# A change to a kernel

A Trainium2 kernel in raw Bass. Each change is traced through the code before it is run; then its result is given, and at the end why.

## The inputs

From the reference program:

~~~python
D_MODEL = 1024
BATCH = 1
SEQ = 1024
DEPTH = 1
RWKV_HEADS = 8
RWKV_HEAD_DIM = 64
RWKV_WIDTH = RWKV_HEADS * RWKV_HEAD_DIM
DECAY_LORA = 64
AAA_LORA = 64
MV_LORA = 32
GATE_LORA = 128
GN_EPS = 64e-5
SG_GROUPS = 8
SG_GROUP_DIM = 64
SG_WIDTH = SG_GROUPS * SG_GROUP_DIM
SG_CHUNK = 128
RWKV_COLS = 3 * RWKV_WIDTH + DECAY_LORA + AAA_LORA + GATE_LORA
SG_COLS = 2 * SG_WIDTH
GATE_COLS = 2 * D_MODEL
IN_COLS = RWKV_COLS + SG_COLS + GATE_COLS
N_EXPERTS = 16
N_EXPERT_GROUPS = 4
EXPERTS_PER_GROUP = N_EXPERTS // N_EXPERT_GROUPS
TOP_K = 2
D_FF_EXPERT = 512
MOE_BLOCK = 128
LN_EPS = 1e-5
DEEPNORM_ALPHA = (2 * DEPTH) ** 0.25
DEEPNORM_BETA = (8 * DEPTH) ** -0.25
kernel_name = 'hybrid_rwkv7_spatialgate_grouped_moe_deepnorm'
_drawn_inputs = setup_inputs
def setup_inputs(seed: int = 0) -> dict:
    key = jax.random.key(seed)
    ks = iter(jax.random.split(key, 40))
    def nrm(shape, scale):
        return jax.random.normal(next(ks), shape, jnp.float32) * scale
    def unif(shape, lo, hi):
        return jax.random.uniform(next(ks), shape, jnp.float32, lo, hi)
    L, D, W, S = DEPTH, D_MODEL, RWKV_WIDTH, SG_WIDTH
    return {
        'x': nrm((BATCH, SEQ, D), 1.0),
        'c': nrm((BATCH, D), 1.0),
        'w_mod': nrm((L, D, 6 * D), 0.5 * D ** -0.5),
        'b_mod': nrm((L, 6 * D), 0.01),
        'w_in': nrm((L, D, IN_COLS), D ** -0.5),
        'rwkv_mu': unif((L, RWKV_COLS), 0.0, 1.0),
        'w0': unif((L, W), -5.0, 0.0),
        'w2': nrm((L, DECAY_LORA, W), 0.5 * DECAY_LORA ** -0.5),
        'a0': nrm((L, W), 0.1),
        'a2': nrm((L, AAA_LORA, W), AAA_LORA ** -0.5),
        'g2': nrm((L, GATE_LORA, W), GATE_LORA ** -0.5),
        'k_k': 0.85 + nrm((L, W), 0.05),
        'k_a': 1.0 + nrm((L, W), 0.05),
        'r_k': nrm((L, RWKV_HEADS, RWKV_HEAD_DIM), 0.1),
        'gn_g': 1.0 + nrm((L, W), 0.05),
        'gn_b': nrm((L, W), 0.01),
        'vm0': nrm((L - 1, W), 0.1),
        'vm1': nrm((L - 1, W, MV_LORA), W ** -0.5),
        'vm2': nrm((L - 1, MV_LORA, W), MV_LORA ** -0.5),
        'sg_ln_g': 1.0 + nrm((L, S), 0.05),
        'sg_ln_b': nrm((L, S), 0.01),
        'w_s': nrm((L, SG_GROUPS, SG_CHUNK, SG_CHUNK), SG_CHUNK ** -0.5),
        'b_s': 1.0 + nrm((L, SG_GROUPS, SG_CHUNK), 0.05),
        'w_branch_a': nrm((L, W, D), W ** -0.5),
        'w_branch_b': nrm((L, S, D), S ** -0.5),
        'w_out': nrm((L, D, D), DEEPNORM_BETA * D ** -0.5),
        'ln1_g': 1.0 + nrm((L, D), 0.05),
        'ln1_b': nrm((L, D), 0.01),
        'router_w': nrm((D, N_EXPERTS), D ** -0.5),
        'router_b': nrm((N_EXPERTS,), 0.01),
        'e_gate': nrm((L, N_EXPERTS, D, D_FF_EXPERT), D ** -0.5),
        'e_up': nrm((L, N_EXPERTS, D, D_FF_EXPERT), D ** -0.5),
        'e_down': nrm((L, N_EXPERTS, D_FF_EXPERT, D), DEEPNORM_BETA * D_FF_EXPERT ** -0.5),
        'ln2_g': 1.0 + nrm((L, D), 0.05),
        'ln2_b': nrm((L, D), 0.01),
    }
def setup_inputs(seed=0):
    import zlib
    import numpy as np
    out = dict(_drawn_inputs(seed))
    spreads = {}
    factors = {'a0': 2.75,
     'gn_b': 4.354,
     'sg_ln_g': 2.706,
     'sg_ln_b': 14.574,
     'ln2_b': 5.709,
     'gn_g': 3.354}
    for name, (base, spread) in spreads.items():
        noise = np.random.default_rng([zlib.crc32(name.encode()), seed]).standard_normal(out[name].shape)
        drawn = base * np.exp(spread * noise) if base else spread * noise
        out[name] = __import__('jax').numpy.asarray(drawn.astype(out[name].dtype))
    for name, factor in factors.items():
        out[name] = (out[name] * factor).astype(out[name].dtype)
    return out
~~~

## The kernel

This version passes the check below. Parts that the changes do not touch are left out, as marked.

~~~python
from contextlib import ExitStack
import numpy as np
import concourse.bass as bass
from concourse import mybir
F32 = mybir.dt.float32
F32R = mybir.dt.float32r
I32 = mybir.dt.int32
U32 = mybir.dt.uint32
ALU = mybir.AluOpType
ACT = mybir.ActivationFunctionType
AX = mybir.AxisListType
ds = bass.ds
P = 128
D = 1024
T = 1024
KC = D // P
NT = T // P
W = 512
NP = W // P
C = 64
NC = T // C
E = 16
# ... lines 23 to 27 left out
ALPHA = 2.0 ** 0.25
# ... lines 29 to 44 left out
Z_V, Z_U, Z_GATE = 14, 18, 22
# ... lines 46 to 72 left out
def build(nc, a, out):
# ... lines 74 to 78 left out
    n2_d = nc.dram_tensor("n2_scratch", (T, D), F32, kind="Internal").ap()
    slot_d = nc.dram_tensor("slot_scratch", ((NB + 2) * P, 1), I32, kind="Internal").ap()
    ys_d = nc.dram_tensor("ys_scratch", ((NB + 1) * P, D), F32, kind="Internal").ap()
    with ExitStack() as top:
        sems = {}
        def sem(name):
            if name not in sems:
                sems[name] = nc.alloc_semaphore(name=name)
            return sems[name]
        def phase_ends(keep=()):
            nc.clear_and_free_semaphores([x for n, x in sems.items() if n not in keep])
            for n in [n for n in sems if n not in keep]:
                del sems[n]
            nc.all_engine_barrier()
        def tiles(stack):
            def sb(name, shape, dt=F32):
                return stack.enter_context(nc.sbuf_tensor(name, shape, dt))
            return sb
        sb = tiles(top)
        ps = top.enter_context(nc.psum_tensor("ps", [P, 8, 512], F32))
# ... lines 99 to 105 left out
        def row(name):
            s, n = ROWS[name]
            return a["rows"][s:s + n].partition_broadcast(P)
        def bank(b, n=512):
            return ps[:, b, 0:n]
        def banks(b):
            return ps[:, b:b + 2, :].rearrange("p a n -> p (a n)")
        with ExitStack() as mixer:
            msb = tiles(mixer)
            gate1b = msb("gate1b", [P, D])
# ... lines 116 to 144 stand in the diff
            with ExitStack() as e:
                env["weights"] = expert_weights(tiles(e), env)
                with ExitStack() as s:
                    route(tiles(s), env, logits, dest, wts, bounds, slot_d)
                    phase_ends(keep=[n for n in sems if n.startswith("e_w")])
                with ExitStack() as s:
                    run_experts(tiles(s), env, bounds, slot_d, n2_d, ys_d, gate2_d)
                    phase_ends()
            with ExitStack() as s:
                combine(tiles(s), env, rt, x1_d, dest, wts, ys_d, out)
                phase_ends()
def project_and_gate(sb, env, yb_d, gate2_d):
    nc, a, ps, k, col, row, bank, banks, sem = (env[n] for n in ("nc", "a", "ps", "k", "col", "row", "bank", "banks", "sem"))
    modc, hT, ring, gate1b = env["modc"], env["hT"], env["ring"], env["gate1b"]
    rt, at, bt, kt, vt = (env[n] for n in ("rt", "at", "bt", "kt", "vt"))
    xs, xn = kt[:, 0:2, :], kt[:, 2:4, :]
    gateb, gate2b = vt[:, 0, :], vt[:, 1, :]
    vg = rt[:].rearrange("p q (a n) -> p (q a) n", n=W)
    u, yb = at[:, 0:2, :], bt[:, 0:2, :]
    macc = [x.rearrange("p a t -> p (a t)") for x in (at[:, 2:4, :], kt[:, 0:2, :], bt[:, 2:4, :])]
    stats = sb("stats", [P, NT, 2, 6])
    mv = sb("mv", [P, NT, 2])
    cond = sb("cond", [P, KC])
    mod_w = sb("mod_w", [P, 3, 2 * D])
# ... lines 169 to 175 left out
    consts_in, x_in, x_norm, x_turned = sem("consts_in"), [sem("x_in0"), sem("x_in1")], sem("x_norm"), sem("x_turned")
    x_stats, x_rstd, h_evac, h_ready = sem("x_stats"), sem("x_rstd"), sem("h_evac"), sem("h_ready")
    w_in_slot = [sem(f"w_slot{i}") for i in range(4)]
    mod_slot = [sem(f"mod_slot{i}") for i in range(3)]
    cond_ready, mod_acc, mod_mm, mod_ready = sem("cond_ready"), sem("mod_acc"), sem("mod_mm"), sem("mod_ready")
    v_mm, v_gelu, v_var, v_rstd, v_norm, v_scaled = (sem(n) for n in ("v_mm", "v_gelu", "v_var", "v_rstd", "v_norm", "v_scaled"))
    u_mm, u_gelu, s_mm, s_read, yb_ready = (sem(n) for n in ("u_mm", "u_gelu", "s_mm", "s_read", "yb_ready"))
    yb_out, dve_chain, pool_chain, gate2_out = [sem("yb_out0"), sem("yb_out1")], sem("dve_chain0"), sem("pool_chain0"), sem("gate2_out")
    rows_in = sem("rows_in")
# ... lines 185 to 187 left out
    with nc.Block() as block:
        @block.sync
        def _(sp):
# ... lines 191 to 193 left out
            def load_mod(n):
                if n >= 3:
                    sp.wait_ge(mod_acc, n - 2)
                j, kc = divmod(n, KC)
                sp.dma_start(mod_w[:, n % 3, :], a["w_mod"][kc * P:(kc + 1) * P, j * 2 * D:(j + 1) * 2 * D]).then_inc(mod_slot[n % 3], 16)
            for n in range(KC):
                load_mod(n)
            for n, g in enumerate((Z_V, Z_V + 2, Z_U, Z_U + 2)):
# ... lines 202 to 207 stand in the diff
        @block.scalar
        def _(act):
            for i in range(NT):
                if i >= 2:
                    act.wait_ge(x_norm, i - 1)
                act.dma_start(xs[:, i % 2, :], a["x"][i * P:(i + 1) * P, :]).then_inc(x_in[i % 2], 16)
                if i == 0:
                    act.dma_start(gateb, row("gate1")).then_inc(rows_in, 16)
                    act.dma_start(gate2b, row("gate2")).then_inc(rows_in, 16)
# ... lines 217 to 225 left out
                if i >= 1:
                    act.wait_ge(x_turned, i)
                    act.copy(hT[:, :, (i - 1) * P:i * P], banks(2 * ((i - 1) % 2)).rearrange("p (k t) -> p k t", k=KC)).then_inc(h_evac, 1)
            act.wait_ge(x_turned, NT)
            act.copy(hT[:, :, (NT - 1) * P:], banks(2 * ((NT - 1) % 2)).rearrange("p (k t) -> p k t", k=KC)).then_inc(h_evac, 1)
            act.wait_ge(mod_ready, 1)
            act.wait_ge(h_evac, NT)
            for kc in range(1, KC, 2):
                act.activation(hT[:, kc, :], hT[:, kc, :], ACT.Identity, bias=modc[:, 0, kc:kc + 1], scale=modc[:, 1, kc:kc + 1]).then_inc(h_ready, 1)
            for i in range(NT):
                act.wait_ge(v_mm, i + 1)
                act.activation(vg[:, i, :], bank(i % 4), ACT.Gelu_apprx_tanh).then_inc(v_gelu, 1)
            for p in range(NP):
                if p >= 2:
                    act.wait_ge(yb_ready, p - 1)
                for h in range(2):
                    act.wait_ge(u_mm, 2 * p + h + 1)
                    act.activation(u[:, p % 2, h * 512:(h + 1) * 512], bank((2 * p + h) % 4), ACT.Gelu_apprx_tanh).then_inc(u_gelu, 1)
                if p == 0:
                    act.wait_ge(v_var, 1)
                    act.activation(vmv[:, :, 1:2], vmv[:, :, 1:2], ACT.Sqrt).then_inc(v_rstd, 1)
            for p in range(NP):
                act.wait_ge(yb_ready, p + 1)
                act.dma_start(yb_d[p], yb[:, p % 2, :]).then_inc(yb_out[p % 2], 16)
            act.wait_ge(mod_ready, 2)
            act.dma_start(gate2_d, gate2b).then_inc(gate2_out, 16)
        @block.vector
        def _(dve):
# ... lines 254 to 258 left out
            def mod_row(n):
                j, kc = divmod(n, KC)
                dve.wait_ge(mod_slot[n % 3], 16 * (n // 3 + 1))
                if kc == 0:
                    dve.tensor_scalar(macc[j], mod_w[:, n % 3, :], cond[:, kc:kc + 1], None, ALU.mult).then_inc(mod_acc, 1)
                else:
                    dve.wait_ge(mod_acc, n)
                    dve.scalar_tensor_tensor(out=macc[j], in0=mod_w[:, n % 3, :], scalar=cond[:, kc:kc + 1], in1=macc[j],
                                             op0=ALU.mult, op1=ALU.add).then_inc(mod_acc, 1)
            def mod_column(i, name, plus, src):
                return dve.scalar_tensor_tensor(out=modc[:, i, :], in0=src, scalar=plus,
                                                in1=env["cols"][:, COLS[name][0]:COLS[name][0] + KC], op0=ALU.add, op1=ALU.add)
# ... lines 271 to 284 left out
            dve.wait_ge(mod_mm, 1)
            mod_column(0, "shift1", 0.0, ps[:, 4, 0:KC])
            mod_column(1, "scale1", 1.0, ps[:, 4, KC:2 * KC]).then_inc(mod_ready, 1)
            dve.wait_ge(mod_ready, 1)
            dve.wait_ge(h_evac, NT)
            for kc in range(0, KC, 2):
                dve.tensor_scalar(hT[:, kc, :], hT[:, kc, :], modc[:, 1, kc:kc + 1], modc[:, 0, kc:kc + 1], ALU.mult, ALU.add).then_inc(h_ready, 1)
            for i in range(NT):
# ... lines 293 to 296 left out
                mod_row(KC + i)
# ... lines 298 to 303 left out
            for i in range(NT):
# ... lines 305 to 310 stand in the diff
                    dve.wait_ge(yb_out[p % 2], 16)
                dve.wait_ge(rows_in, 112)
                dve.tensor_tensor(yb[:, p % 2, :].rearrange("p (n t) -> p n t", t=P), banks(4 + 2 * (p % 2)).rearrange("p (n t) -> p n t", t=P),
                                  bsb[:, p, :].unsqueeze(1).to_broadcast([P, NT, P]), ALU.add).then_inc(s_read, 1)
# ... lines 315 to 326 stand in the diff
            pool.wait_ge(consts_in, 48)
# ... lines 328 to 334 left out
        def _(pe):
# ... lines 336 to 344 left out
            def mod_columns(j, at_, b, c0):
                for c in range(KC):
                    ins = pe.matmul(ps[:, b, c0 + c:c0 + c + 1], macc[j][:, at_ + c * P:at_ + (c + 1) * P], k["ones"][:, 0:1], start=True, stop=True)
                return ins
            def mod_row(j, at_, b):
                for h in range(2):
                    ins = pe.matmul(bank(b + h), k["ones"], macc[j][:, at_ + h * 512:at_ + (h + 1) * 512], start=True, stop=True)
                return ins
            pe.wait_ge(mod_acc, KC)
            mod_columns(0, 0, 4, 0)
            mod_columns(0, D, 4, KC).then_inc(mod_mm, 1)
# ... lines 356 to 359 left out
            for i in range(NT):
                if i >= 4:
                    pe.wait_ge(v_gelu, i - 3)
                for half in range(2):
                    for kc in range(KC):
                        ins = pe.matmul(ps[:, i % 4, half * 256:half * 256 + 256], hT[:, kc, i * P:(i + 1) * P], z_w[half][:, :, kc, :],
                                        start=(kc == 0), stop=(kc == KC - 1))
                ins.then_inc(v_mm, 1)
            def mix(p):
                pe.wait_ge(v_scaled, NT)
# ... lines 370 to 377 stand in the diff
                        ins = pe.matmul(ps[64 * h:64 * h + 64, 4 + 2 * (p % 2) + i // 4, (i % 4) * P:(i % 4 + 1) * P],
                                        vg[:, i, 64 * g:64 * g + 64], wst[:, g, :], start=True, stop=True)
                ins.then_inc(s_mm, 1)
            for p in range(NP):
                n = 2 + p // 2
                weights_here(pe, n)
                for h in range(2):
                    m = 2 * p + h
                    pe.wait_ge(v_gelu, NT)
                    if m >= 4:
                        pe.wait_ge(u_gelu, m - 3)
# ... lines 389 to 403 stand in the diff
    reset = sb("reset", [P, T])
    zraw = sb("zraw", [P, 2, T + 1])
    dz = sb("dz", [P, T])
    wa = sb("wa", [P, T])
# ... lines 408 to 419 left out
    S = {n: sem(n) for n in names}
    w_slot = [sem(f"p_w_slot{i}") for i in range(3)]
    g_out, b_out = sem("p_g_out"), sem("p_b_out")
    NZ = 14
    dst_of = [None, None] + [t for p in range(NP) for t in ((rt, p), (kt, p), (vt, p))]
    with nc.Block() as block:
        @block.sync
        def _(sp):
            sp.dma_start(reset[:], a["chunk_start"]).then_inc(S["p_reset_in"], 16)
# ... lines 429 to 435 stand in the diff
            for p in range(NP):
# ... lines 437 to 592 left out
def run_recurrence(sb, env, gates_d, ys_d):
    nc, a, ps, k, col, row, bank, banks, sem = (env[n] for n in ("nc", "a", "ps", "k", "col", "row", "bank", "banks", "sem"))
    hT, ring, rt, at, bt, kt, vt, pc = (env[n] for n in ("hT", "ring", "rt", "at", "bt", "kt", "vt", "pc"))
# ... lines 596 to 601 left out
    S = {n: sem("c_" + n) for n in names}
    gw = [sem("c_gw0"), sem("c_gw1")]
# ... lines 604 to 622 left out
    def chunk(t, c, h):
        return t[64 * h:64 * h + 64, :, ds(c * C, C)]
    def decay(c, h):
        return pc[64 * h:64 * h + 64, :, ds(c, 1)].to_broadcast([64, NP, C])
    with nc.Block() as block:
        @block.sync
        def _(sp):
# ... lines 630 to 642 stand in the diff
            with sp.Fori(0, NI - 1) as i:
                for q in range(2):
# ... lines 645 to 650 left out
            sp.wait_ge(zeros_out, 16)
        @block.gpsimd
# ... lines 653 to 662 stand in the diff
                for h in range(2):
                    ins = pool.tensor_copy(diag(m["abd"], h), chunk(at, c, h))
                ins.then_inc(S["abd"], 1)
                pool.wait_ge(S["abd"], c + 2)
                pool.wait_ge(S["v_tr"], c + 1)
                for h in range(2):
# ... lines 669 to 675 stand in the diff
                ins.then_inc(S["bhbd"], 1)
                pool.wait_ge(S["bhbd"], c + 2)
                pool.wait_ge(S["xraw"], c + 2)
                pool.wait_ge(S["Z_mm"], 3 * c + 1)
# ... lines 680 to 686 stand in the diff
            with pool.Fori(0, NC) as c:
                body(c)
# ... lines 689 to 702 stand in the diff
                    ins.then_inc(S[n], 1)
                def evac(b, ready, value, dst, done):
                    act.wait_ge(S[ready], value + 1)
                    act.copy(dst[:], quads(b)).then_inc(S[done], 1)
# ... lines 707 to 724 left out
                        sigmoid(c, 0)
                act.wait_ge(S["r4_mm"], c + 2)
# ... lines 727 to 733 stand in the diff
                ins.then_inc(S["yout"], 1)
            with act.Fori(0, NC) as c:
                body(c)
# ... lines 737 to 743 stand in the diff
                    ins = dve.tensor_copy(diag(m["bbd"], h), chunk(bt, c, h))
                ins.then_inc(S["bbd"], 1)
                dve.wait_ge(S["kh_tr"], c + 1)
                for h in range(2):
                    ins = dve.tensor_tensor(diag(m["khbd"], h), chunk(kt, c, h), decay(c, h), ALU.mult)
                ins.then_inc(S["khbd"], 1)
                def masked(b, ready, dst, name, done):
                    dve.wait_ge(S[ready], c + 2)
                    dve.tensor_tensor(dst[:], quads(b), mask(name), ALU.mult).then_inc(S[done], 1)
# ... lines 753 to 756 left out
                dve.tensor_tensor(m["R"][:], m["Y"][:], mask("ident"), ALU.add).then_inc(S["R1"], 1)
# ... lines 758 to 767 left out
                dve.tensor_tensor(m["R"][:], m["R"][:], quads(5), ALU.add).then_inc(S["R2"], 1)
                dve.wait_ge(S["r4_mm"], c + 2)
                dve.wait_ge(S["R2"], c + 2)
                dve.tensor_tensor(m["R"][:], m["R"][:], quads(0), ALU.add).then_inc(S["R4"], 1)
# ... lines 772 to 777 left out
                    dve.tensor_tensor(m["R"][:], m["R"][:], quads(3), ALU.add).then_inc(S["R"], 1)
# ... lines 779 to 782 left out
                dve.tensor_tensor(m["S"][:], SPC[:], quads(0), ALU.add).then_inc(S["S"], 1)
            with dve.Fori(0, NC) as c:
                body(c)
# ... lines 786 to 792 stand in the diff
                    for n, (x, y) in enumerate(pairs):
# ... lines 794 to 798 left out
                ins.then_inc(S[done], 1)
            def body(c, q):
                def gate_products():
                    pe.wait_ge(gw[q], 16 * turns[0])
                    for h in range(2):
# ... lines 804 to 810 stand in the diff
                work = gate_products()
# ... lines 812 to 863 left out
                each(4, [("S", "rbd"), (U, "RB"), ("V", "RK")], "y_mm")
                fill(16)
            turns = [None]
            with pe.Fori(0, NI) as i:
# ... lines 868 to 879 stand in the diff
    tmp = sb("tmp", [P, T])
    eps = sb("eps", [P, 1])
    norm_after = {0: 0, 1: 1, 3: 2, 5: 3}
    names = ("w_b w_a yb_in gg_in0 gg_in1 bo_in0 bo_in1 mean_mm var_mm yc sq sd gn ya pb_mm pa_mm mb ma chain pchain "
             "gin0 gin1 eps").split()
    S = {n: sem("x_" + n) for n in names}
    wo_hi = yb[:].rearrange("p q (a n) -> p (q a) n", a=2)
    wo_in = {n: sem("o_" + n) for n in ("o_in", "o2_in")}
# ... lines 888 to 894 stand in the diff
                    sp.wait_ge(S["mb"], min(n - 1, KC))
# ... lines 896 to 904 stand in the diff
        @block.scalar
        def _(act):
            act.wait_ge(S["eps"], 1)
            for p in range(NP):
                if p >= 2:
                    act.wait_ge(S["ya"], p - 1)
                act.dma_start(gg[:, p % 2, :], g_d[p]).then_inc(S[f"gg_in{p % 2}"], 16)
                act.dma_start(bo[:, p % 2, :], bonus_d[p]).then_inc(S[f"bo_in{p % 2}"], 16)
                if p >= 1:
                    act.wait_ge(S["var_mm"], p)
                    act.activation(sq[:, (p - 1) % 2, :], banks(2), ACT.Sqrt, bias=eps[:]).then_inc(S["sd"], 1)
            act.wait_ge(S["var_mm"], NP)
            act.activation(sq[:, (NP - 1) % 2, :], banks(2), ACT.Sqrt, bias=eps[:]).then_inc(S["sd"], 1)
        @block.gpsimd
        def _(pool):
            def square(p):
                pool.wait_ge(S["yc"], p + 1)
                if p >= 2:
                    pool.wait_ge(S["gn"], p - 1)
                pool.tensor_tensor(sq[:, p % 2, :], yc[:, p % 2, :], yc[:, p % 2, :], ALU.mult).then_inc(S["sq"], 1)
# ... lines 925 to 936 left out
        def _(dve):
# ... lines 938 to 950 left out
                dve.tensor_tensor(yc[:, p % 2, :], rt[:, p, :], banks(0), ALU.subtract).then_inc(S["yc"], 1)
# ... lines 952 to 964 left out
            for j in range(KC):
                dve.wait_ge(S["pa_mm"], j + 1)
                dve.wait_ge(S[f"gin{j % 2}"], 16 * ((KC + j) // 2 + 1))
                dve.tensor_tensor(tmp[:], banks(4 + 2 * (j % 2)), gs[:, j % 2, :], ALU.mult).then_inc(S["ma"], 1)
                dve.wait_ge(S["ma"], j + 1)
                dve.wait_ge(S["mb"], KC)
                link(dve.tensor_tensor(mixed[:, j, :], mixed[:, j, :], tmp[:], ALU.add))
        @block.tensor
        def _(pe):
            def heads(b, src, done):
# ... lines 975 to 984 stand in the diff
            pe.wait_ge(S["yb_in"], 16)
# ... lines 986 to 992 stand in the diff
                    if p:
                        pe.wait_ge(S["sd"], p)
                    heads(2, sq[:, p % 2, :], "var_mm")
                    if p + 1 < NP:
                        pe.wait_ge(S["yc"], p + 1)
                        heads(0, rt[:, p + 1, :], "mean_mm")
            pe.wait_ge(S["w_a"], 16)
            pe.wait_ge(S["ya"], NP)
            for j in range(KC):
                if j < 2:
# ... lines 1003 to 1014 stand in the diff
    names = "x_in rows_in rw_in o_in o2_in o_mm stat sd x1r x1s x1 stat2 sd2 n2 n2_out n2_tr h2 r_mm chain res o_read x1_out".split()
    Q = {n: sem("o_" + n) for n in names}
    with nc.Block() as block:
        @block.sync
        def _(sp):
            sp.dma_start(rows[:, 0, :], row("ln1_g")).then_inc(Q["rows_in"], 16)
            sp.dma_start(rows[:, 1, :], row("ln1_b")).then_inc(Q["rows_in"], 16)
            sp.dma_start(rw[:], a["router_w"].rearrange("(k p) n -> p k n", p=P)).then_inc(Q["rw_in"], 16)
# ... lines 1023 to 1037 stand in the diff
        @block.scalar
        def _(act):
            for i in range(NT):
                act.wait_ge(Q["stat"], i + 1)
                act.activation(mv[:, 0, 1:2], mv[:, 0, 1:2], ACT.Sqrt).then_inc(Q["sd"], 1)
                act.wait_ge(Q["stat2"], i + 1)
                act.activation(mv[:, 1, 1:2], mv[:, 1, 1:2], ACT.Sqrt).then_inc(Q["sd2"], 1)
# ... lines 1045 to 1050 left out
                ins.then_inc(Q["h2"], 1)
        @block.gpsimd
        def _(pool):
            pool.wait_ge(Q["rows_in"], 32)
            for i in range(NT):
                pool.wait_ge(Q["x1r"], i + 1)
                pool.tensor_tensor(x1[i], x1[i], rows[:, 0, :], ALU.mult).then_inc(Q["x1s"], 1)
                pool.wait_ge(Q["x1s"], i + 1)
                pool.tensor_tensor(x1[i], x1[i], rows[:, 1, :], ALU.add).then_inc(Q["x1"], 1)
        @block.vector
        def _(dve):
# ... lines 1062 to 1066 left out
            def norm(src, dst, w, stat, sd, i, done):
                for h in range(2):
                    ins = dve.bn_stats(st[:, 2 * w + h, :], src[:, h * 512:(h + 1) * 512])
                link(ins)
                link(dve.bn_aggr(mv[:, w, :], st[:, 2 * w:2 * w + 2, :].rearrange("p a b -> p (a b)")))
                dve.tensor_scalar(mv[:, w, 1:2], mv[:, w, 1:2], LN_EPS, None, ALU.add).then_inc(Q[stat], 1)
                dve.wait_ge(Q[sd], i + 1)
                link(dve.reciprocal(mv[:, w, 1:2], mv[:, w, 1:2]))
                return dve.tensor_scalar(dst, src, mv[:, w, 0:1], mv[:, w, 1:2], ALU.subtract, ALU.mult).then_inc(Q[done], 1)
            for i in range(NT):
                dve.wait_ge(Q["o_mm"], i + 1)
# ... lines 1078 to 1091 stand in the diff
        def _(pe):
            pe.wait_ge(Q["o_in"], 16)
# ... lines 1094 to 1101 left out
            def turn(i):
                pe.wait_ge(Q["n2"], i + 1)
                if i:
                    pe.wait_ge(Q["h2"], i)
# ... lines 1106 to 1125 left out
    full = [env["sem"](f"e_w{n}") for n in "gud"]
# ... lines 1127 to 1130 left out
def route(sb, env, logits, dest, wts, bounds, slot_d):
    nc, a, ps, k, row, sem, small = (env[n] for n in ("nc", "a", "ps", "k", "row", "sem", "small"))
# ... lines 1133 to 1139 left out
    first = sb("r_first", [P, E])
# ... lines 1141 to 1147 left out
    S = {n: sem("r_" + n) for n in names}
# ... lines 1149 to 1248 left out
def run_experts(sb, env, bounds, slot_d, n2_d, ys_d, gate2_d):
    nc, a, ps, k, bank, banks, sem, modc = (env[n] for n in ("nc", "a", "ps", "k", "bank", "banks", "sem", "modc"))
# ... lines 1251 to 1254 left out
    FIRST, LAST = range(2)
    gate2b = env["gate1b"]
# ... lines 1257 to 1267 left out
    S = {n: sem("e_" + n) for names in signals.values() for n in names.split()}
# ... lines 1269 to 1283 left out
    def over_blocks(eng, steps):
        def expert(e, following):
            first, last = bound(eng, e, FIRST), bound(eng, e, LAST)
# ... lines 1287 to 1296 left out
    with nc.Block() as block:
# ... lines 1298 to 1320 left out
        def _(act):
# ... lines 1322 to 1330 left out
            def split(e, n, used):
                act.wait_ge(full[n], 16 * (e + 1))
                need(act, **{("g_mm", "gu_mm", "d_mm")[n]: used})
                for h in range(2):
                    act.copy(half(hi[n], h), half(raw[n], h)).then_inc(S[HI[n]], 1)
# ... lines 1336 to 1355 left out
        def _(dve):
            start_above_zero(dve, "vector")
            def split(e, n):
                for h in range(2):
                    dve.wait_ge(S[HI[n]], 2 * e + h + 2)
                    dve.tensor_tensor(half(lo[n], h), half(raw[n], h), half(hi[n], h).bitcast(F32), ALU.subtract).then_inc(S[LO[n]], 1)
# ... lines 1362 to 1386 left out
        def _(pe):
# ... lines 1388 to 1403 left out
            def steps(b, e, _):
                need(pe, x_hi=b + 1, hid=b)
                for n, done in ((GATE, "g_mm"), (UP, "gu_mm")):
                    w = [lambda kc, t=t: t[:, kc, :] for t in (hi[n], lo[n])]
                    split_product(bank(n), (x_hi, x_lo), w, KC, n, e, lambda: need(pe, x_lo=b + 1)).then_inc(S[done], 1)
                turn(b + 1, b + 1)
                need(pe, hid=b + 1, h_hi=b, h_lo=b)
                for kc in range(FC):
                    ins = pe.transpose(ps[:, 4, kc * P:(kc + 1) * P], hid[:, kc * P:(kc + 1) * P], k["ident"])
                ins.then_inc(S["ht_mm"], 1)
                need(pe, h_hi=b + 1, y=b)
                for h in range(2):
                    w = [lambda kc, t=t: t[:, kc, h * 512:(h + 1) * 512] for t in (hi[DOWN], lo[DOWN])]
                    ins = split_product(bank(6 + h), (h_hi, h_lo), w, FC, DOWN, e, lambda: need(pe, h_lo=b + 1))
                ins.then_inc(S["d_mm"], 1)
            turn(0, 0)
# ... lines 1420 to 1426 stand in the diff
    x1b = sb("x1_back", [P, NT // 2, D])
    x1 = [rt[:, i, :] if i < NT // 2 else x1b[:, i - NT // 2, :] for i in range(NT)]
    rows = sb("rows3", [P, 2, D])
    st = sb("st3", [P, R, 2, 6])
    mv = sb("mv3", [P, R, 3])
    names = "rows_in x1_in first stat sd chain shift n s1 fin".split()
    S = {n: sem("f_" + n) for n in names}
    fetched, stored = ([sem(f"f_{n}{i}") for i in range(R)] for n in ("fetched", "stored"))
    with nc.Block() as block:
        @block.sync
# ... lines 1437 to 1442 stand in the diff
                sp.dma_start(out[i * P:(i + 1) * P, :], f[:, i % R, :]).then_inc(stored[i % R], 16)
# ... lines 1444 to 1446 left out
        def _(pool):
# ... lines 1448 to 1457 left out
            for i in range(NT):
# ... lines 1459 to 1461 left out
                pool.tensor_tensor(f[:, i % R, :], f[:, i % R, :], rows[:, 1, :], ALU.add).then_inc(S["fin"], 1)
# ... lines 1463 to 1544 left out
~~~

## The check

Each version is built for the chip and then run in the instruction-level simulator with its race detector on. The run must end, and the outputs must be finite and agree with the reference within bounds. A version can fail by a data race, a semaphore race, a deadlock, NaN or inf, wrong values, a read of memory that it has not written, or a refusal by the build. The simulator fills memory that was never written with NaN and refuses most reads of bytes that still belong to an earlier tile. The race detector takes semaphore waits and drains, with what follows from them, as order. Queue order serves between TensorE's matmuls and transposes, except in the row-tile case below; on another engine it does not order a compute instruction's write after an earlier compute instruction's read, whatever the distance. It also counts as data races, when nothing orders them, two engines on one PSUM bank and 32-partition quadrant, reads included; two matmuls from different row tiles of one tiling mode into one bank and quadrant; and two Pool instructions in which different Q7 cores both read or both write the same 16 partitions, the cores being counted from each operand's start partition. A wait on an engine's compute instruction covers its earlier compute instructions. Most reads of SBUF or PSUM bytes last written under another tensor's name are refused, padding included.

## Change 1, to the kernel above

~~~diff
--- before.py
+++ after.py
@@ -116,29 +116,31 @@
             env = dict(nc=nc, a=a, ps=ps, k=k, cols=cols, col=col, row=row, bank=bank, banks=banks, sem=sem,
                        modc=modc, small=small, consts=consts, gate1b=gate1b, tiles=tiles, phase_ends=phase_ends)
             gate2_d = nc.dram_tensor("gate2_scratch", (P, D), F32, kind="Internal").ap()
+            rt = msb("rt", [P, NP, T])
+            logits = msb("logits", [P, NT, E])
+            through = mixer.enter_context(ExitStack())
+            ring = tiles(through)("ring", [P, 3, 2, KC, P])
             with ExitStack() as early:
                 esb = tiles(early)
-                rt = msb("rt", [P, NP, T])
                 at, bt, kt, vt = (esb(n, [P, NP, T]) for n in ("at", "bt", "kt", "vt"))
                 pc = esb("pc", [P, NP, NC])
                 hT = esb("hT", [P, KC, T])
-                ring = esb("ring", [P, 3, 2, KC, P])
                 env.update(hT=hT, ring=ring, rt=rt, at=at, bt=bt, kt=kt, vt=vt, pc=pc)
                 with ExitStack() as s:
                     project_and_gate(tiles(s), env, yb_d, gate2_d)
-                    phase_ends()
+                    phase_ends(keep=["p_w_slot0", "p_w_slot1"])
                 with ExitStack() as s:
                     prepare_recurrence(tiles(s), env, g_d, bonus_d)
                     phase_ends()
                 with ExitStack() as s:
                     run_recurrence(tiles(s), env, gates_d, ys_d)
-                    phase_ends()
-            logits = msb("logits", [P, NT, E])
+                    phase_ends(keep=["x_w_b"])
             with ExitStack() as s:
                 x1b = tiles(s)("x1b", [P, NT // 2, D])
                 x1 = [rt[:, i, :] if i < NT // 2 else x1b[:, i - NT // 2, :] for i in range(NT)]
                 mix_branches(tiles(s), env, x1, x1_d, logits, g_d, bonus_d, yb_d, gates_d, n2_d)
                 phase_ends()
+            through.close()
             dest = msb("dest", [P, 2, NT], I32)
             wts = msb("wts", [P, 2, NT])
             bounds = msb("bounds", [1, 2 * E], I32)
@@ -202,6 +204,9 @@
                 sp.dma_start(z_w[n].rearrange("p c k n -> p c (k n)"), a["w_in"][g:g + 2].rearrange("c p n -> p c n")).then_inc(w_in_slot[n], 16)
             for n in range(KC, 3 * KC):
                 load_mod(n)
+            sp.wait_ge(v_mm, NT)
+            for n in range(2):
+                sp.dma_start(ring[:, n].rearrange("p c k n -> p c (k n)"), a["w_in"][2 * n:2 * n + 2].rearrange("c p n -> p c n")).then_inc(sem(f"p_w_slot{n}"), 16)
             for i in range(2):
                 sp.wait_ge(yb_out[i], 32)
             sp.wait_ge(gate2_out, 16)
@@ -305,6 +310,12 @@
                 dve.tensor_scalar(vg[:, i, :], vg[:, i, :], vmv[:, i, 0:1], vmv[:, i, 1:2], ALU.subtract, ALU.mult).then_inc(v_norm, 1)
             for n in range(2 * KC, 3 * KC):
                 mod_row(n)
+            dve.wait_ge(mod_mm, 2)
+            dve.scalar_tensor_tensor(out=gate1b[:], in0=banks(0), scalar=1.0, in1=gateb, op0=ALU.add, op1=ALU.add)
+            dve.scalar_tensor_tensor(out=gate2b, in0=banks(2), scalar=1.0, in1=gate2b, op0=ALU.add, op1=ALU.add)
+            mod_column(2, "shift2", 0.0, ps[:, 7, 0:KC])
+            mod_column(3, "scale2", 1.0, ps[:, 7, KC:2 * KC]).then_inc(mod_ready, 1)
+            dve.wait_ge(mod_ready, 2)
             for p in range(NP):
                 dve.wait_ge(s_mm, p + 1)
                 if p >= 2:
@@ -315,12 +326,6 @@
                 dve.wait_ge(s_read, p + 1)
                 dve.wait_ge(u_gelu, 2 * p + 2)
                 dve.tensor_tensor(yb[:, p % 2, :], yb[:, p % 2, :], u[:, p % 2, :], ALU.mult).then_inc(yb_ready, 1)
-            dve.wait_ge(mod_mm, 2)
-            dve.scalar_tensor_tensor(out=gate1b[:], in0=banks(4), scalar=1.0, in1=gateb, op0=ALU.add, op1=ALU.add)
-            dve.scalar_tensor_tensor(out=gate2b, in0=banks(0), scalar=1.0, in1=gate2b, op0=ALU.add, op1=ALU.add)
-            mod_column(2, "shift2", 0.0, ps[:, 6, 0:KC])
-            mod_column(3, "scale2", 1.0, ps[:, 6, KC:2 * KC]).then_inc(mod_ready, 1)
-            dve.wait_ge(mod_ready, 2)
         @block.gpsimd
         def _(pool):
             pool.wait_ge(rows_in, 112)
@@ -370,8 +375,8 @@
                 pe.wait_ge(rows_in, 112)
                 if p >= 2:
                     pe.wait_ge(s_read, p - 1)
-                if p < 2:
-                    pe.wait_ge(mod_ready, 1)
+                if p == 1:
+                    pe.wait_ge(mod_ready, 2)
                 for i in range(NT):
                     for h in range(2):
                         g = 2 * p + h
@@ -389,15 +394,14 @@
                     for kc in range(KC):
                         ins = pe.matmul(bank(m % 4), z_w[n][:, p % 2, kc, :], hT[:, kc, h * 512:(h + 1) * 512], start=(kc == 0), stop=(kc == KC - 1))
                     ins.then_inc(u_mm, 1)
+            pe.wait_ge(mod_acc, 3 * KC)
+            pe.wait_ge(u_gelu, 2 * NP)
+            mod_row(1, 0, 0)
+            mod_row(2, D, 2)
+            mod_columns(1, D, 7, 0)
+            mod_columns(2, 0, 7, KC).then_inc(mod_mm, 1)
             for p in range(NP):
                 mix(p)
-            pe.wait_ge(mod_acc, 3 * KC)
-            pe.wait_ge(s_read, NP)
-            pe.wait_ge(u_gelu, 2 * NP)
-            mod_row(1, 0, 4)
-            mod_row(2, D, 0)
-            mod_columns(1, D, 6, 0)
-            mod_columns(2, 0, 6, KC).then_inc(mod_mm, 1)
 def prepare_recurrence(sb, env, g_d, bonus_d):
     nc, a, ps, k, col, row, bank, banks, sem = (env[n] for n in ("nc", "a", "ps", "k", "col", "row", "bank", "banks", "sem"))
     hT, ring, rt, at, bt, kt, vt, pc = (env[n] for n in ("hT", "ring", "rt", "at", "bt", "kt", "vt", "pc"))
@@ -429,7 +433,7 @@
             sp.dma_start(lora[0:64, :], a["w2"]).then_inc(S["p_lora_in"], 16)
             sp.dma_start(lora[64:128, :], a["a2"]).then_inc(S["p_lora_in"], 16)
             sp.dma_start(g2[:], a["g2"]).then_inc(S["p_lora_in"], 16)
-            for n in range(NZ // 2):
+            for n in range(2, NZ // 2):
                 if n >= 3:
                     sp.wait_ge(S["p_z_mm"], 4 * (n - 2))
                 sp.dma_start(ring[:, n % 3].rearrange("p c k n -> p c (k n)"), a["w_in"][2 * n:2 * n + 2].rearrange("c p n -> p c n")).then_inc(w_slot[n % 3], 16)
@@ -630,13 +634,14 @@
             for h in range(2):
                 sp.sem_inc(g_out[h], 16)
             def load(c, q):
-                sp.dma_start(ring[:, q, 0].rearrange("p k n -> p (k n)"), a["w_in"][ds(c + Z_GATE, 1)].rearrange("c p n -> p (c n)")).then_inc(gw[q], 16)
+                sp.dma_start(ring[:, 0, q].rearrange("p k n -> p (k n)"), a["w_in"][ds(c + Z_GATE, 1)].rearrange("c p n -> p (c n)")).then_inc(gw[q], 16)
             def store(c):
                 for h in range(2):
                     sp.wait_ge(S["gate_sig"], 2 * c + h + 2)
                     sp.dma_start(gates_d[ds(c, 1), :, h * 512:(h + 1) * 512].rearrange("c p n -> p (c n)"), gst[:, h, :]).then_inc(g_out[h], 16)
             load(0, 0)
             load(1, 1)
+            sp.dma_start(branch_b_weights(ring), a["w_branch_b"].rearrange("(k p) n -> p k n", p=P)).then_inc(sem("x_w_b"), 16)
             sp.wait_ge(nought_ready, 1)
             sp.dma_start(ys_d[E * P:, :].rearrange("(p b) (n c) -> p (b n) c", p=P, c=P),
                          nought[:].unsqueeze(1).to_broadcast([P, (NB + 1 - E) * KC, P])).then_inc(zeros_out, 16)
@@ -653,10 +658,10 @@
         def _(pool):
             start_at_one(pool, "gpsimd")
             pool.memset(nought[:], 0.0).then_inc(nought_ready, 1)
-            for n in "abd bbd kbd rbd vbd bhbd khbd S".split():
+            for n in "abd vbd bhbd".split():
                 ins = pool.memset(m[n][:], 0.0)
             ins.then_inc(S["init"], 1)
-            pool.wait_ge(S["init"], 1)
+            pool.wait_ge(S["init"], 2)
             def body(c):
                 pool.wait_ge(S["u0_mm"], c + 1)
                 pool.wait_ge(S["SPC"], c + 1)
@@ -669,7 +674,7 @@
                     ins = pool.tensor_copy(diag(m["vbd"], h), chunk(vt, c, h))
                 ins.then_inc(S["vbd"], 1)
                 pool.wait_ge(S["vbd"], c + 2)
-                pool.wait_ge(S["init"], 1)
+                pool.wait_ge(S["init"], 2)
                 pool.wait_ge(S["bh_tr"], c + 1)
                 for h in range(2):
                     ins = pool.tensor_tensor(diag(m["bhbd"], h), chunk(bt, c, h), decay(c, h), ALU.mult)
@@ -680,7 +685,7 @@
                 for n in ("o8", "o16", "o32"):
                     ins = pool.tensor_tensor(m[n][:], xraw[:], mask(n), ALU.mult)
                 ins.then_inc(S["offs"], 1)
-                pool.wait_ge(S["init"], 1)
+                pool.wait_ge(S["init"], 2)
                 pool.wait_ge(S["S"], c + 1)
                 pool.wait_ge(S["R2"], c + 2)
                 pool.tensor_tensor(SPC[:], m["S"][:], pc[:, :, ds(c, 1)].to_broadcast([P, NP, P]), ALU.mult).then_inc(S["SPC"], 1)
@@ -689,14 +694,14 @@
         @block.scalar
         def _(act):
             start_at_one(act, "scalar")
-            act.wait_ge(S["init"], 1)
+            act.wait_ge(S["init"], 2)
             def sigmoid(c, h):
                 act.wait_ge(S["gate_mm"], 2 * c + h + 2)
                 act.wait_ge(g_out[h], 16 * c + 16)
                 act.activation(gst[:, h, :], bank(6 + h), ACT.Sigmoid).then_inc(S["gate_sig"], 1)
             def body(c):
                 for n, src, last, at_ in (("kbd", kt, "rk_mm", c), ("rbd", rt, "y_mm", c)):
-                    act.wait_ge(S["init"], 1)
+                    act.wait_ge(S["init"], 2)
                     act.wait_ge(S[last], at_ + 1)
                     for h in range(2):
                         ins = act.copy(diag(m[n], h), chunk(src, c, h))
@@ -727,7 +732,7 @@
                 evac(4, "u0_mm", c + 1, U0, "U0")
                 evac(5, "u_mm", c + 1, U, "U")
                 sigmoid(c, 1)
-                act.wait_ge(S["init"], 1)
+                act.wait_ge(S["init"], 2)
                 act.wait_ge(S["y_mm"], c + 2)
                 for h in range(2):
                     ins = act.copy(chunk(rt, c, h), quads(4)[64 * h:64 * h + 64, :, 64 * h:64 * h + 64])
@@ -737,7 +742,10 @@
         @block.vector
         def _(dve):
             start_at_one(dve, "vector")
-            dve.wait_ge(S["init"], 1)
+            for n in "bbd kbd rbd khbd S".split():
+                ins = dve.memset(m[n][:], 0.0)
+            ins.then_inc(S["init"], 1)
+            dve.wait_ge(S["init"], 2)
             def body(c):
                 dve.wait_ge(S["rb_mm"], c + 1)
                 for h in range(2):
@@ -786,7 +794,7 @@
         @block.tensor
         def _(pe):
             start_at_one(pe, "tensor")
-            pe.wait_ge(S["init"], 1)
+            pe.wait_ge(S["init"], 2)
             def each(b, pairs, done, transpose=False):
                 for p in range(NP):
                     dst = ps[:, b, p * P:(p + 1) * P]
@@ -804,7 +812,7 @@
                         for kc in range(KC):
                             if kc == 0:
                                 pe.wait_ge(S["gate_sig"], 2 * c + 1)
-                            ins = pe.matmul(bank(6 + h), ring[:, q, 0, kc, :], hT[:, kc, h * 512:(h + 1) * 512], start=(kc == 0), stop=(kc == KC - 1))
+                            ins = pe.matmul(bank(6 + h), ring[:, 0, q, kc, :], hT[:, kc, h * 512:(h + 1) * 512], start=(kc == 0), stop=(kc == KC - 1))
                             if kc == KC - 1:
                                 ins.then_inc(S["gate_mm"], 1)
                             yield
@@ -868,12 +876,14 @@
                 turns[0] = i + 1
                 for q in range(2):
                     body(2 * i + q, q)
+def branch_b_weights(ring):
+    return ring[:, 1:3].rearrange("p s c k n -> p (s c k n)").rearrange("p (k n) -> p k n", n=D)
 def mix_branches(sb, env, x1, x1_d, logits, g_d, bonus_d, yb_d, gates_d, n2_d):
     nc, a, ps, k, col, row, bank, banks, sem = (env[n] for n in ("nc", "a", "ps", "k", "col", "row", "bank", "banks", "sem"))
     rt, modc, gate1b = env["rt"], env["modc"], env["gate1b"]
     yb = sb("yb2", [P, NP, T])
     mixed = sb("mixed", [P, KC, T])
-    wab = sb("wab", [P, NP, D])
+    wa, wb = sb("wa_branch", [P, NP, D]), branch_b_weights(env["ring"])
     wob = sb("wob", [P, KC, D // 2])
     gs = sb("gs", [P, 2, T])
     gg, bo, yc, sq = (sb(n, [P, 2, T]) for n in ("gg", "bo", "yc", "sq"))
@@ -888,7 +898,6 @@
     with nc.Block() as block:
         @block.sync
         def _(sp):
-            sp.dma_start(wab[:], a["w_branch_b"].rearrange("(k p) n -> p k n", p=P)).then_inc(S["w_b"], 16)
             sp.dma_start(yb[:], yb_d.rearrange("q p t -> p q t")).then_inc(S["yb_in"], 16)
             for n in range(2 * KC):
                 if n >= 2:
@@ -896,9 +905,10 @@
                 if n >= KC + 2:
                     sp.wait_ge(S["ma"], n - 1 - KC)
                 sp.dma_start(gs[:, n % 2, :], gates_d[n]).then_inc(S[f"gin{n % 2}"], 16)
+                if n == 1:
+                    sp.dma_start(wa[:], a["w_branch_a"].rearrange("(k p) n -> p k n", p=P)).then_inc(S["w_a"], 16)
                 if n == KC - 1:
                     sp.wait_ge(S["pb_mm"], KC)
-                    sp.dma_start(wab[:], a["w_branch_a"].rearrange("(k p) n -> p k n", p=P)).then_inc(S["w_a"], 16)
                     w = a["w_out"].rearrange("(k p) n -> p k n", p=P)
                     sp.dma_start(wob[:], w[:, :, 0:512]).then_inc(wo_in["o_in"], 16)
                     sp.dma_start(wo_hi, w[:, :, 512:1024]).then_inc(wo_in["o2_in"], 16)
@@ -975,10 +985,10 @@
                 for h in range(2):
                     ins = pe.matmul(bank(b + h), k["headmean"], src[:, h * 512:(h + 1) * 512], start=True, stop=True)
                 ins.then_inc(S[done], 1)
-            def project(j, src, done):
+            def project(j, w, src, done):
                 for h in range(2):
                     for q in range(NP):
-                        ins = pe.matmul(bank(4 + 2 * (j % 2) + h), wab[:, q, j * P:(j + 1) * P], src[:, q, h * 512:(h + 1) * 512], start=(q == 0), stop=(q == NP - 1))
+                        ins = pe.matmul(bank(4 + 2 * (j % 2) + h), w[:, q, j * P:(j + 1) * P], src[:, q, h * 512:(h + 1) * 512], start=(q == 0), stop=(q == NP - 1))
                 ins.then_inc(S[done], 1)
             heads(0, rt[:, 0, :], "mean_mm")
             pe.wait_ge(S["w_b"], 16)
@@ -986,7 +996,7 @@
             for j in range(KC):
                 if j >= 2:
                     pe.wait_ge(S["mb"], j - 1)
-                project(j, yb, "pb_mm")
+                project(j, wb, yb, "pb_mm")
                 if j in norm_after:
                     p = norm_after[j]
                     pe.wait_ge(S["sq"], p + 1)
@@ -1003,12 +1013,10 @@
                     pe.wait_ge(S["mb"], KC)
                 else:
                     pe.wait_ge(S["ma"], j - 1)
-                project(j, rt, "pa_mm")
+                project(j, wa, rt, "pa_mm")
     env["phase_ends"](keep=("o_o_in", "o_o2_in"))
-    rows = sb("rows", [P, 2, D])
-    xs = sb("xs2", [P, D])
-    n2 = sb("n2", [P, D])
-    h2 = sb("h2", [P, KC, P])
+    rows, xs, n2 = gg, bo[:, 0, :], bo[:, 1, :]
+    h2 = yc[:, 0, :].rearrange("p (k n) -> p k n", n=P)
     rw = sb("rw", [P, KC, E])
     st = sb("st", [P, 4, 6])
     mv = sb("mv2", [P, 2, 2])
@@ -1023,15 +1031,15 @@
             for i in range(NT):
                 if i:
                     sp.wait_ge(Q["res"], i)
-                sp.dma_start(xs[:], a["x"][i * P:(i + 1) * P, :]).then_inc(Q["x_in"], 16)
+                sp.dma_start(xs, a["x"][i * P:(i + 1) * P, :]).then_inc(Q["x_in"], 16)
                 if i:
                     sp.wait_ge(Q["n2"], i)
-                    sp.dma_start(n2_d[(i - 1) * P:i * P, :], n2[:]).then_inc(Q["n2_out"], 16)
+                    sp.dma_start(n2_d[(i - 1) * P:i * P, :], n2).then_inc(Q["n2_out"], 16)
                 if i > NT // 2:
                     j = i - 1 - NT // 2
                     sp.dma_start(x1_d[j * P:(j + 1) * P, :], x1[i - 1]).then_inc(Q["x1_out"], 16)
             sp.wait_ge(Q["n2"], NT)
-            sp.dma_start(n2_d[(NT - 1) * P:, :], n2[:]).then_inc(Q["n2_out"], 16)
+            sp.dma_start(n2_d[(NT - 1) * P:, :], n2).then_inc(Q["n2_out"], 16)
             sp.dma_start(x1_d[(NT // 2 - 1) * P:, :], x1[NT - 1]).then_inc(Q["x1_out"], 16)
             sp.wait_ge(Q["x1_out"], 16 * (NT // 2))
             sp.wait_ge(Q["n2_out"], 16 * NT)
@@ -1078,14 +1086,14 @@
                 dve.tensor_tensor(tmp[:], banks(2 * (i % 2)), gate1b[:], ALU.mult).then_inc(Q["o_read"], 1)
                 dve.wait_ge(Q["o_read"], i + 1)
                 dve.wait_ge(Q["x_in"], 16 * (i + 1))
-                dve.scalar_tensor_tensor(out=tmp[:], in0=xs[:], scalar=ALPHA, in1=tmp[:], op0=ALU.mult, op1=ALU.add).then_inc(Q["res"], 1)
+                dve.scalar_tensor_tensor(out=tmp[:], in0=xs, scalar=ALPHA, in1=tmp[:], op0=ALU.mult, op1=ALU.add).then_inc(Q["res"], 1)
                 dve.wait_ge(Q["res"], i + 1)
                 norm(tmp[:], x1[i], 0, "stat", "sd", i, "x1r")
                 dve.wait_ge(Q["x1"], i + 1)
                 if i:
                     dve.wait_ge(Q["n2_out"], 16 * i)
                     dve.wait_ge(Q["n2_tr"], i)
-                norm(x1[i], n2[:], 1, "stat2", "sd2", i, "n2")
+                norm(x1[i], n2, 1, "stat2", "sd2", i, "n2")
             dve.wait_ge(Q["r_mm"], NT)
             link(dve.tensor_copy(logits[:].rearrange("p i e -> p (i e)"), bank(6, NT * E)))
         @block.tensor
@@ -1420,7 +1428,7 @@
             over_blocks(pe, steps)
 def combine(sb, env, rt, x1_d, dest, wts, ys_d, out):
     nc, a, row, sem = (env[n] for n in ("nc", "a", "row", "sem"))
-    R = 3
+    R = 5
     ya = [sb(f"ya{i}", [P, D]) for i in range(R)]
     yb = [sb(f"ybb{i}", [P, D]) for i in range(R)]
     f = sb("f", [P, R, D])
@@ -1437,6 +1445,7 @@
         def _(sp):
             sp.dma_start(rows[:, 0, :], row("ln2_g")).then_inc(S["rows_in"], 16)
             sp.dma_start(rows[:, 1, :], row("ln2_b")).then_inc(S["rows_in"], 16)
+            sp.wait_ge(S["first"], 2)
             sp.dma_start(x1b[:], x1_d.rearrange("(i p) n -> p i n", p=P)).then_inc(S["x1_in"], 16)
             for i in range(NT):
                 sp.wait_ge(S["fin"], i + 1)
~~~

### Trace

1. Hunks in the diff's order.
- `build`: `rt`, `logits`, `ring` move ahead of `early`; `ring` lives in `through` until the mix phase ends. Two `phase_ends` calls keep `p_w_slot0`, `p_w_slot1` and `x_w_b`.
- `project_and_gate`, SP: after `v_mm` reaches NT, two loads into `ring[:, 0]` and `ring[:, 1]`.
- `project_and_gate`, DVE: the `mod_mm >= 2` wait and the reads of banks 0 to 3 and 7 move ahead of the mix loop.
- `project_and_gate`, PE: `mix(1)` waits `mod_ready` 2, `mix(0)` drops its wait; the modulation matmuls and their waits for `mod_acc` and `u_gelu` move ahead of all `mix(p)`, and their wait for `s_read` is dropped; banks 4,5 / 0,1 / 6 become 0,1 / 2,3 / 7.
- `prepare_recurrence`: SP loads start at n = 2.
- `run_recurrence`: gate weights in `ring[:, 0, q]`, branch B weights in `ring[:, 1:3]`, memsets shared by Pool and DVE, `init` waits become 2.
- `mix_branches`: separate `wa` and `wb`; `rows`, `xs`, `n2`, `h2` become views of `gg`, `bo`, `yc`.
- `combine`: R = 5, and SP waits `first` 2.

2. Allocation. `ring` is 3·2·8·128·4 = 24576 bytes per partition. `logits` adds 512 bytes to the early phases. In the mix phase `ring` adds 24 KiB, while `rows` (8), `xs` (4), `n2` (4) and `h2` (4) leave, so the net is about 4 KiB. `through.close()` comes after the `x1b` stack has closed and before `dest` is allocated, so release order is last in, first out. `combine` grows by 6 tiles of 4 KiB after the expert stack is gone. The full total cannot be formed, since several allocations are left out.

3. Prefetch in the projection phase. SP waits `v_mm` 8, so the matmuls on `z_w[0]` and `z_w[1]` are complete. The u matmuls use `z_w[n]` with n = 2 + p // 2, that is 2 and 3. The definition of `z_w` is left out, so its overlap with `ring` cannot be settled. The semaphore side is plain: slots 0 and 1 each rise to 16 and survive `phase_ends`. In the next phase n = 2 fills slot 2, and n = 3 waits `p_z_mm` 4 before it takes slot 0 to 32. Those are the same totals as before.

4. New bank plan. Does `mix(0)` overwrite bank 4 while DVE still reads it in `mod_column(0, ...)`? PE first waits `mod_acc` 3·KC = 24. DVE makes that increment after those reads and after `dve.wait_ge(mod_ready, 1)`, so the wait covers the reads. `mix(1)` uses banks 6 and 7, and `pe.wait_ge(mod_ready, 2)` orders it after the DVE reads of bank 7. Banks 0 to 3 held the u products; `pe.wait_ge(u_gelu, 2 * NP)` covers their ScalarE reads. The bank plan is ordered, provided those waits can be met.

5. Can `u_gelu` reach 2·NP = 8 before any `mix(p)`? PE's u loop by hand:
- m = 0 to 3: no `u_gelu` wait; banks 0 to 3 filled.
- m = 4 needs `u_gelu` 1, m = 5 needs 2, m = 6 needs 3, m = 7 needs 4.

ScalarE by hand:
- p = 0: waits `u_mm` 1 and 2, increments `u_gelu` to 2, then waits `v_var` 1 for the square root.
- p = 1: waits `u_mm` 3 and 4, increments `u_gelu` to 4.
- p = 2: first executes `if p >= 2: act.wait_ge(yb_ready, p - 1)`, that is `yb_ready >= 1`.

PE can therefore issue all eight u products and reach `pe.wait_ge(u_gelu, 2 * NP)` with `u_gelu` at 4. ScalarE raises it further only after `yb_ready` 1.

6. Who raises `yb_ready`? The printed increment is the DVE multiply at the end of the mix loop: `dve.tensor_tensor(yb[:, p % 2, :], ..., ALU.mult).then_inc(yb_ready, 1)`. ScalarE's final loop waits `yb_ready` up to NP = 4, which matches exactly four increments there. For p = 0 that multiply follows `dve.wait_ge(s_mm, 1)`. After the change DVE does not even reach that wait until `dve.wait_ge(mod_mm, 2)` is met.

`mod_mm` becomes 2 through `mod_columns(2, 0, 7, KC).then_inc(mod_mm, 1)`, which PE issues after `pe.wait_ge(u_gelu, 2 * NP)`. `s_mm` becomes 1 in `mix(0)`, later still on PE. The cycle is:
- PE at `u_gelu >= 8`, value 4;
- ScalarE at `yb_ready >= 1`, value 0;
- DVE at `mod_mm >= 2`, value 1, with `s_mm` still 0 behind it.

7. Is there another way out? The double buffer `u = at[:, 0:2, :]` is the reason for ScalarE's wait, and the ScalarE block is not altered. In the old order PE ran every `mix(p)` straight after the u products. `s_mm` 1 led to `yb_ready` 1, then to `u_gelu` 5 and 6, and p = 3 went the same way; only afterwards did PE wait for 8. The new order removes that path. Pool's part feeds `v_scaled`, which is consumed inside `mix(p)`, beyond the blocked wait. The hang holds on every schedule.

8. `run_recurrence`. The gate loads and the matmul both use `ring[:, 0, q]`. Branch B weights cover `ring[:, 1:3]`, 4096 elements, viewed as 4 × 1024, which matches the source. Its `x_w_b` is the name that `mix_branches` looks up and waits at 16. `init` gets one increment from Pool and one from DVE, and the waits printed in the diff ask for 2. The eight zeroed tiles split into 3 and 5 with none lost. Aliases of `ring` in the omitted lines are unknown.

9. `mix_branches` and `combine`. `w_a` now loads into its own tile, so no reader of B weights is overwritten. The views over `gg`, `bo` and `yc` are used after a `phase_ends` barrier, and those tiles stay allocated under their own names. In `combine` the new wait `first` 2 depends on omitted lines. None of this is reached before step 6's hang.

10. Weighing. The circular wait in `project_and_gate` is certain and lies in the first large phase. The earlier open items are the SBUF total of step 2 and the `z_w` layout beside the prefetch, where the wait on `v_mm` looks matched to slots 0 and 1. The forecast is a deadlock of PE, ScalarE and DVE over `u_gelu`, `yb_ready` and `mod_mm`.

Verdict before the run: it deadlocks (chance of passing: 2 in 100).

### Result

The version deadlocked.

~~~text
DeadlockException: Deadlock detected!
simulate(): machine quiescent with 44 timeline(s) still parked — deadlock:
  core 0 I-109: parked on SemWait { wait: SyncWait { sync_type: semaphore, id: 131, ant_name: Some("yb_out0"), wait_mode: sem_ge_imm, wait_value: Some(32), wait_reg: None }, receive_overhead_ns: 0 }
  core 0 I-200: parked on SemWait { wait: SyncWait { sync_type: semaphore, id: 130, ant_name: Some("yb_ready"), wait_mode: sem_ge_imm, wait_value: Some(1), wait_reg: None }, receive_overhead_ns: 4 }
  core 0 I-433: parked on SemWait { wait: SyncWait { sync_type: semaphore, id: 118, ant_name: Some("mod_mm"), wait_mode: sem_ge_imm, wait_value: Some(2), wait_reg: None }, receive_overhead_ns: 7 }
  core 0 I-817: parked on SemWait { wait: SyncWait { sync_type: semaphore, id: 127, ant_name: Some("u_gelu"), wait_mode: sem_ge_imm, wait_value: Some(8), wait_reg: None }, receive_overhead_ns: 29 }
[cut]
~~~

## Trying a fix

Steps 5 and 6 found this cycle: `u_gelu` 8 is PE's wait, `yb_ready` 1 is ScalarE's, and `mod_mm` 2 is DVE's; `yb_out0` 32 is SP waiting behind them. The same move put the read of `gateb` ahead of DVE's printed wait on `rows_in` 112.

~~~diff
--- before.py
+++ after.py
@@ -311,4 +311,5 @@
             for n in range(2 * KC, 3 * KC):
                 mod_row(n)
+            dve.wait_ge(rows_in, 112)
             dve.wait_ge(mod_mm, 2)
             dve.scalar_tensor_tensor(out=gate1b[:], in0=banks(0), scalar=1.0, in1=gateb, op0=ALU.add, op1=ALU.add)
@@ -385,4 +386,12 @@
                 ins.then_inc(s_mm, 1)
             for p in range(NP):
+                if p == 2:
+                    pe.wait_ge(mod_acc, 3 * KC)
+                    pe.wait_ge(u_gelu, 4)
+                    mod_row(1, 0, 0)
+                    mod_row(2, D, 2)
+                    mod_columns(1, D, 7, 0)
+                    mod_columns(2, 0, 7, KC).then_inc(mod_mm, 1)
+                    pe.wait_ge(mod_ready, 2)
                 n = 2 + p // 2
                 weights_here(pe, n)
@@ -395,10 +404,4 @@
                         ins = pe.matmul(bank(m % 4), z_w[n][:, p % 2, kc, :], hT[:, kc, h * 512:(h + 1) * 512], start=(kc == 0), stop=(kc == KC - 1))
                     ins.then_inc(u_mm, 1)
-            pe.wait_ge(mod_acc, 3 * KC)
-            pe.wait_ge(u_gelu, 2 * NP)
-            mod_row(1, 0, 0)
-            mod_row(2, D, 2)
-            mod_columns(1, D, 7, 0)
-            mod_columns(2, 0, 7, KC).then_inc(mod_mm, 1)
             for p in range(NP):
                 mix(p)
~~~

`u_gelu` reaches 4 without `yb_ready`, and its square root for DVE comes before that. The modulation products then use banks 0 to 3 between u products 3 and 4, and `mod_ready` 2 guards their reuse. PE then issues the last four u products and reaches `mix(0)`, which frees ScalarE. The main risks are faults hidden behind the hang: left-out aliases of `ring` and the `first` 2 wait in `combine`. Chance of passing: 72 in 100.

The patched version passed the check.

The run confirms that the cycle was the fault: with the modulation matmuls between u products 3 and 4, every wait is met. The patched version was not run on a chip. The patch cures the fault and keeps modulation ahead of every `mix(p)`. PE now waits for `mod_acc` 24 and `mod_ready` 2 before the last four u products, so those products can no longer run beside DVE's accumulation of the modulation rows, and `mix(0)` can no longer run beside DVE's modulation reads. The products also use bank 7, beside banks 0 to 3. The added `rows_in` wait was not tested alone; left-out DVE lines may already supply it. Another place, not run, is after `mix(1)`, with DVE's reads moved to match and a wait for `s_read` 2. The wait for `mod_ready` 2 would then have to move from `mix(1)` to `mix(3)`, or PE would wait for products that it has not issued.

## Why change 1 failed

The rule, from the code and the message, is that no increment can come from behind a wait that depends on it. Before the change ScalarE's reuse wait was harmless: every `mix(p)` ran before PE waited for all evacuations, and DVE's mix loop preceded its modulation wait. A chip should hang too: the Trainium skill's page on debugging hangs names unsatisfiable semaphore waits as a cause (not run there).

The trace in hindsight. The forecast was right, and by the real cause; steps 5 and 6 decided it. Step 3 left the `z_w` layout open, step 8 the aliases of `ring`, and step 9 the lines behind `first`, whose engine is not printed; step 7's words on Pool and `v_scaled` also rest on left-out lines. The failing run settles none of the doubts of steps 8 and 9. The patched version keeps the prefetch, the `ring` views and R = 5, so in the simulator those doubts close. No second fault was named.

To carry over. When a producer's matmuls and their wait for all evacuations are moved ahead of a consumer loop, check whether the evacuating engine's buffer-reuse wait is fed by that same loop.
